# A change to a kernel

A Trainium2 kernel in raw Bass. Each change is traced through the code before it is run; then its result is given, and at the end why.

## The inputs

From the reference program:

~~~python
D_MODEL = 1024
BATCH = 1
SEQ = 256
DEPTH = 1
HEAD_DIM = 64
ATTN_GROUPS = ((128, 1), (512, 4), (2048, 16))
N_GROUPS = len(ATTN_GROUPS)
ATTN_HEADS_PER_GROUP = 4
ATTN_GROUP_WIDTH = ATTN_HEADS_PER_GROUP * HEAD_DIM
Q_BLOCK = 128
ROPE_THETA = 10000.0
RWKV_HEADS = 8
RWKV_WIDTH = RWKV_HEADS * HEAD_DIM
DECAY_LORA = 32
ICLR_LORA = 32
GATE_LORA = 96
RWKV_GN_EPS = 64e-5
D_FF = 4 * D_MODEL
PLE_DIM = 256
NORM_EPS = 1e-6
ATTN_QKV_COLS = 3 * N_GROUPS * ATTN_GROUP_WIDTH
RWKV_SPLITS = (RWKV_WIDTH, 2 * RWKV_WIDTH, 3 * RWKV_WIDTH,
               3 * RWKV_WIDTH + DECAY_LORA, 3 * RWKV_WIDTH + DECAY_LORA + ICLR_LORA)
RWKV_COLS = 3 * RWKV_WIDTH + DECAY_LORA + ICLR_LORA + GATE_LORA
GATE_COLS = 2 * D_MODEL
IN_COLS = ATTN_QKV_COLS + RWKV_COLS + GATE_COLS
SB_HEADS = 4
DSA_HEADS = 4
NSA_HEADS = 4
BRANCH_WIDTH = 4 * HEAD_DIM
IDX_HEADS = 4
IDX_DIM = 64
DSA_TOPK = 256
CMP_LEN = 32
CMP_STRIDE = 16
CMP_HIDDEN = 128
SEL_LEN = 64
SEL_TOPN = 16
WINDOW = 512
def setup_inputs(seed=0):
    out = dict(first_inputs(seed))
    for name, value in second_inputs(seed + 1).items():
        if name != "x":
            out[name + "_2"] = value
    return out
def setup_inputs(seed=0):
    import zlib
    import numpy as np
    out = dict(_drawn_inputs(seed))
    spreads = {}
    factors = {'rwkv_k_k': 6.16,
     'rwkv_k_a': 3.393,
     'rwkv_ln_w': 3.925,
     'rwkv_ln_b': 4.059,
     'mix_post_norm': 3.843,
     'ffn_pre_norm': 4.05,
     'ffn_post_norm': 4.598,
     'ple_post_norm': 4.829,
     'norm_mix_2': 3.307,
     'cmp_pos_k_2': 8.0,
     'cmp_w1_k_2': 3.588,
     'cmp_w2_k_2': 3.198,
     'cmp_pos_v_2': 6.583,
     'norm_mem_q_2': 8.0,
     'norm_mem_kv_2': 8.0,
     'norm_ffn_2': 2.813}
    for name, (base, spread) in spreads.items():
        noise = np.random.default_rng([zlib.crc32(name.encode()), seed]).standard_normal(out[name].shape)
        drawn = base * np.exp(spread * noise) if base else spread * noise
        out[name] = __import__('jax').numpy.asarray(drawn.astype(out[name].dtype))
    for name, factor in factors.items():
        out[name] = (out[name] * factor).astype(out[name].dtype)
    return out
~~~

## The kernel

This version passes the check below. Parts that the changes do not touch are left out, as marked.

~~~python
from contextlib import ExitStack
import itertools
import math
import numpy as np
import concourse.bass as bass
from concourse import mybir
F32 = mybir.dt.float32
F32R = mybir.dt.float32r
I32 = mybir.dt.int32
ALU = mybir.AluOpType
ACT = mybir.ActivationFunctionType
AX = mybir.AxisListType.X
# ... lines 13 to 35 left out
def shape_constants():
# ... lines 37 to 58 left out
    for n, keep in enumerate([s >= r, s <= r, (r - s) % 4 == 0, ((r - s) % 4 == 0) & (s <= r),
# ... lines 60 to 97 left out
    def up(self, *name, by=1):
        self.n += by
        assert self.value.setdefault(name, self.n) == self.n, (self.handle, name)
        return self.handle
    def land(self, *name):
        return self.up(*name, by=16)
    def at(self, *name):
        assert self.value[name] if Count.known else True, name
        return self, self.value.get(name, 0)
# ... lines 107 to 124 left out
class Turns:
# ... lines 126 to 135 left out
    def alone(self, g):
        while self.go("alone", g):
            pass
# ... lines 139 to 206 left out
def program(nc, A, consts, vecs, pt, out):
    with ExitStack() as ctx:
# ... lines 209 to 213 left out
        PSUM = ctx.enter_context(nc.psum_tensor("psum", [128, 8, 512], F32))
# ... lines 215 to 226 left out
        for n, (off, size) in enumerate(PARTS):
# ... lines 228 to 242 left out
        def rview(off, n):
            size, a, x = min((size, a, m) for m, (x, (a, size)) in enumerate(zip(parts_mem, PARTS)) if a <= off and off + n <= a + size)
# ... lines 245 to 311 left out
        mt = view3(P + 11776, 2, 1024)
# ... lines 313 to 350 left out
        for i, (o_rel, o_acc, o_e, o_et) in enumerate(((P + 11264, P + 30760, P + 25128, P + 25640),
# ... lines 352 to 355 left out
        for i, (o_e, o_et, o_ec, o_etc) in enumerate(((P + 23080, P + 23592, P + 24616, P + 24104),
# ... lines 357 to 423 left out
        ulr = rview3(OU, 8, 256)
        ST = {"st1": Stream("st1", w_in, slots_1, [s for _, s in slots_1], rview3(OR + 2048 * 3, 8, 256), ulr,
                            [rview(OR + 2048 * 4, 2048), rview(OR + 2048 * 1, 2048)]),
              "st2": Stream("st2", w2in, slots_2, [s for _, s in slots_2], rview3(OR + 2048 * 2, 8, 256), ulr,
                            [rview(OR + 2048 * 4, 2048), rview(OR + 2048 * 1, 2048)]),
              "ff": Stream("ff", None, slots_f, [s for _, s in slots_f], None, None,
                           [rview(P + 24064, 2048), rview(P + 26112, 2048)], rview(P + 19968, 4096)),
              "fn": Stream("fn", None, slots_n, [s for _, s in slots_n], None, None,
                           [rview(P + 21504, 2048), rview(P + 23552, 2048)], rview(P + 17408, 4096))}
        HEAD = {"ff": (2, plan_f), "in2": (2, plan_2), "fn": (1, plan_n)}
        DOWN = {"dn1": (A["w_ff_out"][0], hid1, 32, P + 3072, P + 19968), "dn2": (A["w_ffn_out_2"][0], hid2, 22, P + 3072, P + 17408)}
        WO = {"wo1": (A["w_out"][0], [P + 15360 + 2048 * n for n in range(4)], mHi, mLo),
# ... lines 436 to 442 stand in the diff
        x_in = [count("x_in0"), count("x_in1")]
        id_in, vec_in, const_in, lora_in, pt_in, xr_in, mem_in, cw2_in, out_done = [
            count(n) for n in ("id_in", "vec_in", "const_in", "lora_in", "pt_in", "xr_in", "mem_in", "cw2_in", "out_done")]
        w1_in = count("w1_in")
        gain_in = {k: count("gain_" + k) for k in ("ff", "pg", "in2", "fi")}
        slot_in = [count(f"slot_in{n}") for n in range(8)]
        ple_pe, ple_act = count("ple_pe"), count("ple_act")
        seam_pe, seam_act, seam_dve, seam_pool = [count("seam_" + n) for n in ("pe", "act", "dve", "pool")]
        head_pe = count("head_pe")
        z_act, z_dve, z_pool = count("z_act"), count("z_dve"), count("z_pool")
        split_act, split_dve = count("split_act"), count("split_dve")
        main_pe, main_act, main_dve, main_pool = [count("main_" + n) for n in ("pe", "act", "dve", "pool")]
# ... lines 455 to 457 left out
        up_pe, up_act, up_dve = [count("up_" + n) for n in ("pe", "act", "dve")]
# ... lines 459 to 476 left out
        def sync_program(e):
# ... lines 478 to 482 left out
            def load(name, n, pieces, *until):
                for event in tenant[n]:
                    q.wait_ge(*event)
                for j, piece in enumerate(pieces):
# ... lines 487 to 490 left out
            def stream(tag, turn):
                st = ST[tag]
                for j, (pieces, _) in enumerate(st.slots):
                    load((tag, j), turn[j % 3], [cols(*p) for p in pieces], main_pe.at(tag, j, 1))
            def head(tag, W, slots):
                for n, s in enumerate(slots):
                    load((tag, "head", n), s, [cols(W, c0, w, 0, 8, d0, 256) for c0, w, d0 in HEAD[tag][1][n][0]], head_pe.at(tag, n))
            def squares(tag, slots, n0=0):
                W = WO[tag][0]
                for n, s in enumerate(slots, n0):
                    load((tag, n), s, [cols(W, 512 * (n % 2), 512, 4 * (n // 2), 4, 0, 512)], wo_pe.at(tag, "y", 1, 1))
            def down(tag, ring, at):
                W, K = DOWN[tag][0], DOWN[tag][2]
                for n in range(K // 2):
                    load((tag, n), ring[(at + n) % 6], [cols(W, 0, 1024, 2 * n, 2, 0, 1024)], down_pe.at(tag, 1, 2 * n + 1))
            for n in range(2):
                _, src = cols(A["w_ple"][0], 512 * n, 512, 0, 2, 512 * n, 1024)(0)
                e.dma_start(w_ple[:, :, 512 * n:512 * n + 512], src).then_inc(ple_in[n].land("ple"), 16)
            stream("st1", (0, 2, 5))
            tenant[4], tenant[1], tenant[3] = [(main_pe.at("st1", j, 1),) for j in (22, 23, 23)]
# ... lines 511 to 518 stand in the diff
            for tag, name in (("ff", "mix_post_norm"), ("pg", "ffn_post_norm"), ("in2", "ple_post_norm")):
                e.dma_start(gain[tag], A[name].rearrange("a n -> (a n)").partition_broadcast(128)).then_inc(gain_in[tag].land("gain"), 16)
            head("ff", A["w_ff_in"][0], ring[:2])
# ... lines 522 to 528 stand in the diff
            tenant[6] = (seam_dve.at("in2", 1, "pt", 1), seam_act.at("in2", 1, "ps", 1))
            def up2(b, n):
                load((b, 0), n, [cols(A["w_up_2"][0, b], 0, 1024, 0, 2, 0, 1024)], up_pe.at(b, 1, 1))
            for j, (pieces, _) in enumerate(st.slots):
                load(("st2", j), (3, 0, 5)[j % 3], [cols(*p) for p in pieces], main_pe.at("st2", j, 1))
                if j == 1:
                    q.wait_ge(*wo_pe.at("pg", "y", 1, 1))
                    for h, name in enumerate(("cmp_w1_k_2", "cmp_w1_v_2")):
                        for s in range(2):
                            e.dma_start(w1_sb[64 * h:64 * h + 64, 16 * s:16 * s + 16, :],
                                        A[name][0][1024 * s:1024 * s + 1024, :].rearrange("(l d) n -> d l n", d=64)).then_inc(w1_in.land(h, s), 16)
                    for o, name in ((0, "cmp_w2_k_2"), (64, "cmp_w2_k_2"), (128, "cmp_w2_v_2"), (192, "cmp_w2_v_2")):
                        e.dma_start(cw2[:, o:o + 64], A[name][0]).then_inc(cw2_in.land(o), 16)
# ... lines 542 to 547 left out
            squares("wo2", (6,))
            q.wait_ge(*up_dve.at(1, 1, 1))
            e.dma_start(mem_sb, A["mem_2"][0].rearrange("(i p) d -> p i d", p=128)).then_inc(mem_in.land("mem"), 16)
            squares("wo2", (5, 1, 4), 1)
# ... lines 552 to 557 left out
            q.wait_ge(*wo_pe.at("wo2", "y", 1, 1))
            e.dma_start(gain["fi"], A["norm_final_2"].partition_broadcast(128)).then_inc(gain_in["fi"].land("gain"), 16)
            ring = (4, 2, 3, 0, 5, 1)
            head("fn", A["w_ffn_in_2"][0], ring[:1])
            for j, (pieces, _) in enumerate(ST["fn"].slots):
                load(("fn", j), ring[(1 + j) % 6], [cols(A["w_ffn_in_2"][0], *p[1:]) for p in pieces], main_pe.at("fn", j, 1))
            down("dn2", ring, 22)
# ... lines 565 to 569 left out
        def tensor_program(e, turns):
            q = Waits(e)
            free = {b: () for b in range(8)}
            pa, pg = itertools.cycle((2, 3, 4)), itertools.cycle((0, 1))
# ... lines 574 to 595 left out
            def turn_parts(tag, i, x, made):
                for b in range(2):
                    q.wait_ge(*made(i, b))
                    n = turned_bank(tag, i, b)
                    p = bank(n)
                    for c in range(4):
                        t = tr(quarters(p)[:, c, :], x[:, i, 512 * b + 128 * c:512 * b + 128 * c + 128])
                    t.then_inc(wo_pe.up(tag, "t", i, b), 1)
                    free[n] = [wo_dve.at(tag, "tl", i, b)]
                    yield
            def seam(tag, i, at_once=False):
                yield
                if at_once:
                    for _ in turn(tag, i, XN):
                        pass
# ... lines 611 to 620 left out
            def head(tag, banks, freed, late):
                slots, plan = HEAD[tag]
                for i in range(2):
                    for n in range(slots):
# ... lines 625 to 629 left out
                        for j, m in enumerate(plan[n][1]):
# ... lines 631 to 645 left out
            def feature_chunk(st, j, b, widths, freed, late):
# ... lines 647 to 649 left out
                for h, m in enumerate(widths):
# ... lines 651 to 755 left out
            y_read = {"wo1": lambda i, n: [seam_dve.at("ff", i, "pt", n), seam_act.at("ff", i, "ps", n)],
                      "pg": lambda i, n: [seam_act.at("in2", i, "sg", n)], "wo2": lambda i, n: [seam_dve.at("mq", i, "add", n)]}
# ... lines 758 to 774 left out
            def down_first(tag):
                K = DOWN[tag][2]
# ... lines 777 to 780 left out
            def down_second(tag, read):
                K = DOWN[tag][2]
# ... lines 783 to 789 left out
            def down_columns(tag):
                K = DOWN[tag][2]
# ... lines 792 to 800 left out
            def nothing(*_):
                pass
# ... lines 803 to 824 left out
            def qkv():
                for s in range(3, 7):
                    yield from feature_chunk(st1, s, next(pg), plan_z[s][1], z_read(s), nothing)
                yield from token_range(st1, V_AT, 2, 512, lambda i: [main_act.at("v", 0, i)], nothing)
                yield from token_range(st1, V_AT + 2, 1, 256, lambda i: [main_act.at("v", 1, i)], nothing)
# ... lines 830 to 832 left out
            def gate(r, late):
                yield from token_range(st1, GATE_AT[r], 2, 512, lambda i: [main_act.at("g1", r, i)], late)
# ... lines 835 to 837 left out
            rw_bank = itertools.cycle((4, 5, 6, 7))
            def rwkv():
# ... lines 840 to 849 left out
                for h in range(2):
                    bs = [next(rw_bank) for _ in range(2)]
                    os_ = [bank(b) for b in bs]
                    for j in range(2):
                        c = 2 * h + j
                        for n, name in enumerate(("w", "a")):
# ... lines 856 to 859 left out
                    for n, name in enumerate(("w", "a")):
# ... lines 861 to 908 left out
                def turned():
                    for n, (src, event) in enumerate(((A4, "b"), (KM, "kt"))):
# ... lines 911 to 1122 left out
                        free[b] = [rw_dve.at("h", 1)]
                    yield
                def second():
                    received(1)
                    keyed(1, 0)
                    yield
                    keyed(1, 1)
                    yield
                    yield from state(1)
                yield from strict()
                yield from turned()
                yield from chain()
# ... lines 1135 to 1141 stand in the diff
                for i in range(2):
                    for hh in range(2):
                        W = 128 * (i + 1)
                        nb = 3 * (i + 1)
                        bs = [next(pa) for _ in range(i + 2)]
                        for b in bs:
                            bank(b)
                        q.wait_ge(*rope_dve.at("qk", 5, "sum"))
                        def score(par, g, b, o):
                            half = half_rows[par]
                            return mm(PSUM[:, bs[b], o:o + W], qk[half, 2 * g + hh, 128 * i:128 * i + 128], qk[half, 6 + 2 * g + hh, 0:W], True, True)
                        if i == 0:
# ... lines 1154 to 1187 left out
                        q.wait_ge(*main_act.at("v", 1, 1))
# ... lines 1189 to 1200 left out
            def up3(tag, K, ring):
                for i in range(2):
                    a = slice(128 * i, 128 * i + 128)
                    for n in range(2):
                        b = next(ring)
                        p = bank(b)
                        q.wait_ge(*up_dve.at(tag, "o", i if tag == "r" else 1))
                        for k in range(K):
                            q.wait_ge(*up_dve.at(tag, "w", k))
                            c = slice(512 * n, 512 * n + 512)
                            wh, wl = up_wh[tag][k][:, c], up_wl(tag, k)[:, c]
                            mm(p, up_oh[tag][:, k, a], wh, k == 0, False)
                            mm(p, up_oh[tag][:, k, a], wl, False, False)
                            t = mm(p, up_ol[tag][:, k, a], wh, False, k == K - 1)
# ... lines 1215 to 1221 stand in the diff
                for _ in range(4):
                    turns.go("up", ups)
# ... lines 1224 to 1230 stand in the diff
            turns.beside(first_rows, turn_parts("wo1", 1, mt, lambda i, b: up_dve.at("m", i, b)), 1)
            turns.beside(block("wo1", 1, (1, 3)), seam("ff", 0), 9)
            def ff_in(tag):
                yield from head(tag, (0, 1, 2), lambda n: [main_dve.at(tag, n)], nothing)
                n = HEAD[tag][0]
                for j in range(len(ST[tag].slots)):
                    if ST[tag].wide(j):
                        yield from wide_chunk(ST[tag], j, 4 + 2 * (j % 2), [main_dve.at(tag, n + j, "x")])
                    else:
                        yield from feature_chunk(ST[tag], j, (n + j) % 4, [128, 128], [main_dve.at(tag, n + j)], nothing)
            def seam_gate(i):
                yield
                yield from turn_parts("pg", i, H, lambda i, b: seam_dve.at("pg", i, "h", b))
# ... lines 1244 to 1247 left out
            turns.beside(block("pg", 1, (1, 3)), seam("in2", 0), 9)
            st2 = ST["st2"]
            def rotate2(n):
                if n >= 2:
                    m = 1 if n == 6 else 2
                    rotate("in2", n, m, rz2[n % 2][:, 0:m, :])
            def read2(n):
                return [main_act.at("qa", n) if n < 2 else rope_act.at("in2", n)]
            turns.beside(head("in2", (0, 2), read2, lambda n: rotate2(n - 1)), seam("in2", 1, True), 3)
            def main_b():
                for n in range(2, 7):
                    yield from feature_chunk(st2, n - 2, next(pg), plan_2[n][1], read2(n), lambda n=n: rotate2(n - 1))
# ... lines 1260 to 1266 stand in the diff
                    if r == 4:
                        yield from ups[0]
                        yield from ups[1]
            def stick():
                bs = [next(pa2) for _ in range(3)]
                p0, p1 = [bank(b) for b in bs[:2]], bank(bs[2])
                q.wait_ge(*main_act.at("qa", 1))
                def last(par):
                    for hh in range(2):
                        o = 256 * par + 128 * hh
                        t = mm(p1[:, o:o + 128], QA[half_rows[par], 2 + hh, 128:256], QA[half_rows[par], hh, 128:256], True, True)
                    return t
# ... lines 1279 to 1314 left out
                for i in range(2):
                    q.wait_ge(*main_act.at("vt2", i))
# ... lines 1317 to 1448 left out
            for _ in range(2):
                turns.go("up", ups[2])
            turns.go("up", ups[2])
            rows = turn_parts("wo2", 0, mt2, lambda i, b: up_dve.at(2, i, b))
            turns.go("rows", rows)
            turns.alone(ups[2])
            turns.alone(rows)
            def fill():
                yield from turn_parts("wo2", 1, mt2, lambda i, b: up_dve.at(2, i, b))
                yield
            def two_norms():
                rows = seam("mq", 0)
                next(rows)
# ... lines 1462 to 1466 left out
                yield from rows
            first_rows = block("wo2", 0, (0, 2))
# ... lines 1469 to 1471 left out
            turns.beside(block("wo2", 1, (1, 3)), two_norms(), 3)
# ... lines 1473 to 1491 left out
            pm = [itertools.cycle((2, 3, 4)), itertools.cycle((5, 6, 7))]
# ... lines 1493 to 1561 left out
        def scalar_program(e, turns):
            q = Waits(e)
            pa, pg = itertools.cycle((2, 3, 4)), itertools.cycle((0, 1))
# ... lines 1565 to 1581 left out
            def turn_parts(tag, i):
                for b in range(2):
                    n = turned_bank(tag, i, b)
                    q.wait_ge(*wo_pe.at(tag, "t", i, b))
                    act(WO[tag][2][:, 4 * b:4 * b + 4, 128 * i:128 * i + 128], quarters(bank(n)), ACT.Identity,
                        scale=1.0 if tag == "pg" else 0.5).then_inc(wo_act.up(tag, "th", i, b), 1)
                    yield
# ... lines 1589 to 1627 left out
            def feature_chunk(st, j, widths, read):
                steps = 1 + len(widths)
                for n in range(steps):
# ... lines 1631 to 1648 left out
            def split_wo(tag, n, *events):
                whole, hi = slot(held(tag, n)), rview(WO[tag][1][n], 2048)
                q.wait_ge(*landed(tag, n))
                for event in events:
                    q.wait_ge(*event)
                for h in range(2):
                    c = slice(1024 * h, 1024 * h + 1024)
                    copy(hi[:, c], whole[:, c]).then_inc(wo_act.up(tag, "hi", n, h), 1)
# ... lines 1657 to 1672 left out
            for n, (o, name) in enumerate(((lo[0:32, 0:512], "rwkv_w2"), (lo[32:64, 0:512], "rwkv_a2"), (lo[0:96, 512:1024], "rwkv_g2"))):
# ... lines 1674 to 1695 left out
            def z_read(s, b):
# ... lines 1697 to 1701 left out
                for n, (p, j, m) in enumerate(pieces):
# ... lines 1703 to 1715 left out
            def qkv():
# ... lines 1717 to 1719 left out
                def read_v(r, w):
                    return lambda i, p: copy(vtok[:, i, 512 * r:512 * r + w], p[:, 0:w]).then_inc(main_act.up("v", r, i), 1)
# ... lines 1722 to 1726 left out
            def gate(r):
                def read(i, p):
                    if r < 2:
                        q.wait_ge(*rw_pe.at("X21"))
                    act(gates_sb[:, i, 512 * r:512 * r + 512], p, ACT.Tanh, scale=0.5).then_inc(main_act.up("g1", r, i), 1)
# ... lines 1732 to 1735 left out
            rw_bank = itertools.cycle((4, 5, 6, 7))
# ... lines 1737 to 1876 left out
            def attention():
# ... lines 1878 to 1903 left out
                over = at_pe.at("o", 1, 1)
                up_rows("a", 0, 2, at_act.at("o", 1, 1))
                yield
                for k in range(2):
                    up_columns("a", k, over)
                    yield
                up_rows("r", 0, 1, over, rw_dve.at("o", 0))
                yield
                for k in range(2):
                    up_columns("r", k, over)
                    yield
            def up_columns(tag, k, over):
                q.wait_ge(*landed(tag, k // 2))
                q.wait_ge(*over)
# ... lines 1918 to 1925 left out
                    yield
            def up_a():
                for n in range(4):
                    if n < 2:
                        up_columns("r", 2 + n, at_pe.at("o", 1, 1))
                    yield
            ups = up_a()
            over = [rw_dve.at("o", 1), rw_pe.at("yt", 1)]
            def rwkv_up():
                for n in range(4):
                    next(rw_bank)
                    if n == 0:
# ... lines 1938 to 1943 stand in the diff
                yield from turns.paired(gates(), attention())
                for _ in range(4):
                    turns.go("up", ups)
# ... lines 1947 to 1955 stand in the diff
            def seam(tag, i, banks):
                for n in range(2):
                    q.wait_ge(*wo_pe.at("wo1", "y", i, n))
                    post_square(tag, i, n, bank(banks[n]))
                halves_square(tag, i, "h")
                for _ in range(3):
                    yield
            first_rows = block()
            for _ in range(3):
                turns.go("wo", first_rows)
            turns.beside(first_rows, turn_parts("wo1", 1), 1)
            turns.beside(block(), seam("ff", 0, (0, 2)), 9)
            def relu2(n, b):
                if n >= 2:
                    q.wait_ge(*main_dve.at("ff", n - 2))
                act(rl[n % 2], halves(bank(b)), ACT.Relu).then_inc(main_act.up("ff", n), 1)
            def swiglu(n, b):
                if n >= 2:
                    q.wait_ge(*main_dve.at("fn", n - 2))
                act(sl[n % 2], bank(b)[:, 0:256], ACT.Sigmoid).then_inc(main_act.up("fn", n), 1)
            def low_sum(tag, n, b):
                if n >= HEAD[tag][0] + 3:
                    q.wait_ge(*main_dve.at(tag, n - 2, "x"))
                copy(rh[n % 2], PSUM[:, b:b + 2, 256:512]).then_inc(main_act.up(tag, n, "x"), 1)
            def swiglu_wide(n, b):
# ... lines 1981 to 1983 left out
                act(sl[n % 2], rl[n % 2][:, 0, :], ACT.Sigmoid).then_inc(main_act.up("fn", n), 1)
# ... lines 1985 to 2000 left out
            def seam_gate(i):
# ... lines 2002 to 2004 left out
                for n in ((0, 1, 2), (3,))[i]:
                    split_wo("pg", n)
                yield
                yield from turn_parts("pg", i)
# ... lines 2009 to 2035 left out
            def read2(n, b):
                if n < 2:
                    copy(QA[:, 2 * n:2 * n + 2, :], halves(bank(b))).then_inc(main_act.up("qa", n), 1)
# ... lines 2039 to 2042 left out
            def read_vt(i, p):
                copy(vt[:, i, 0:256], p[:, 0:256])
                act(g12[:, 12 * i:12 * i + 12], p[:, 448:460], ACT.Tanh, scale=0.5).then_inc(main_act.up("vt2", i), 1)
            def main_b():
                for n in range(2, 7):
                    b = next(pg)
                    yield from feature_chunk(st2, n - 2, plan_2[n][1], lambda: read2(n, b))
                    if n == 6:
                        q.wait_ge(*rope_pool.at("in2", 5))
                        for m, half in enumerate(half_rows[::-1]):
# ... lines 2053 to 2057 left out
            pa2 = itertools.cycle((2, 3, 4))
# ... lines 2059 to 2065 left out
            ups = [up_0(), up_steps(), up_steps()]
            def gate_parts(r, n):
# ... lines 2068 to 2073 left out
                if (r, n) == (5, 4):
                    split_wo("wo2", 0, stick_act.at("o"), up_pe.at(0, 1, 1))
                if (r, n) == (5, 6):
                    up_rows(2, 0, 2, up_pe.at(0, 1, 1), *attended(2))
            def gates_main():
                for r in range(6):
                    def read(i, p):
                        if r >= 2:
                            q.wait_ge(*cmp_pe.at("w1", 3, 1))
                        act(half_of(gate2[r // 2], i, r % 2), p, ACT.Tanh, scale=0.5).then_inc(main_act.up("g2", r, i), 1)
                    for n, _ in enumerate(token_range(st2, 7 + 2 * r, 2, read)):
                        gate_parts(r, n)
                        yield
                    if r == 4:
                        yield from ups[0]
                        yield from ups[1]
# ... lines 2090 to 2177 left out
            split_wo("wo2", 1, up_pe.at(1, 1, 1))
            for _ in range(2):
                turns.go("up", ups[2])
            turns.go("up", ups[2])
            rows = turn_parts("wo2", 0)
            turns.go("rows", rows)
            turns.alone(ups[2])
            turns.alone(rows)
            split_wo("wo2", 2, *everything)
            split_wo("wo2", 3)
            def fill():
                yield from turn_parts("wo2", 1)
# ... lines 2190 to 2201 left out
            def two_norms():
                rows = seam_add("mq", 0)
                next(rows)
                for _ in range(7):
                    yield
                yield from rows
# ... lines 2208 to 2216 left out
            pm = [itertools.cycle((2, 3, 4)), itertools.cycle((5, 6, 7))]
# ... lines 2218 to 2257 left out
        def vector_program(e, turns):
            q = Waits(e)
            pa, pg = itertools.cycle((2, 3, 4)), itertools.cycle((0, 1))
# ... lines 2261 to 2282 left out
            def nothing(*_):
                pass
# ... lines 2285 to 2289 left out
            def post_norm(tag, i, rows, h, hsrc, between=nothing):
                ss, rs = norm_ss[tag, i][:, 0:2], norm_ss[tag, i][:, 2:3]
                if 0 in rows:
                    gained(tag, i, 0, rows[0])
# ... lines 2294 to 2298 left out
                if 1 in rows:
                    gained(tag, i, 1, rows[1])
# ... lines 2301 to 2316 left out
            def turn_parts(tag, i):
                a = slice(128 * i, 128 * i + 128)
                for b in range(2):
                    n = turned_bank(tag, i, b)
                    q.wait_ge(*wo_act.at(tag, "th", i, b))
                    stt(WO[tag][3][:, 4 * b:4 * b + 4, a], quarters(bank(n)), 1.0 if tag == "pg" else 0.5,
                        WO[tag][2][:, 4 * b:4 * b + 4, a].bitcast(F32), ALU.mult, ALU.subtract) \
                        .then_inc(wo_dve.up(tag, "tl", i, b), 1)
                    yield
# ... lines 2326 to 2381 left out
            def split_wo(tag, n, parts=(0, 1)):
                whole, hi, lo_ = slot(held(tag, n)), rview(WO[tag][1][n], 2048), rview(slot_at(held(tag, n)), 2048)
                for h in parts:
                    c = slice(1024 * h, 1024 * h + 1024)
                    q.wait_ge(*wo_act.at(tag, "hi", n, h))
                    tt(lo_[:, c], whole[:, c], hi[:, c].bitcast(F32), ALU.subtract).then_inc(wo_dve.up(tag, "lo", n, h), 1)
# ... lines 2388 to 2411 left out
            def z_read(s):
                pieces = [(64, 0, 1), (96, 1, 1)] if s == 0 else [(128, 0, 2)]
                for n, (p, j, m) in enumerate(pieces):
# ... lines 2415 to 2446 left out
            rw_bank = itertools.cycle((4, 5, 6, 7))
            def rwkv():
# ... lines 2449 to 2555 left out
                def strict():
# ... lines 2557 to 2560 left out
                    for i in range(2):
                        for p in range(2):
# ... lines 2563 to 2565 left out
                            for n, (x, r) in enumerate(((XA4[i], lower), (XB4[i], upper))):
                                e.copy_predicated(x[r, :, p, :], rep(first_sub[r], 4).bitcast(I32), quarters(o[r, 256:512])) \
                                    .then_inc(rw_dve.up("xl", i, p, n), 1)
                    for i in range(2):
                        q.wait_ge(*rw_dve.at("ls", i, 1))
                        for g, (x, r, w) in enumerate(((XA[i], lower, upper), (XB[i], upper, lower))):
# ... lines 2572 to 2612 left out
                        e.tensor_copy(TL[i][lower], o[half_rows[1 - i]]).then_inc(rw_dve.up("S", i), 1)
# ... lines 2614 to 2637 left out
                    yield
                def second():
                    received(1)
                    keyed(1, 0)
                    yield
                    keyed(1, 1)
                    yield
                    yield from state(1)
                yield from strict()
                yield from turned()
                yield from chain()
                yield from state(0)
                yield from turns.paired(second(), normed(0))
# ... lines 2651 to 2658 stand in the diff
                ma = const(C_MA, 768)
                yield
                yield
                for i in range(2):
                    for hh in range(2):
                        W, nb = 128 * (i + 1), 3 * (i + 1)
                        bs = [bank(next(pa)) for _ in range(i + 2)]
                        for par in range(2):
                            sm = at_sm[par]
                            nm, den, rden = sm_at[par]
                            q.wait_ge(*at_pe.at("s", i, hh, par))
                            if i == 0:
# ... lines 2671 to 2677 left out
                            for n, (ps, mask, dst) in enumerate(pieces):
# ... lines 2679 to 2703 left out
                    up_columns("a", k)
                    yield
                up_rows("r", 0, 1)
                yield
                up_columns("r", 0)
                yield
            def up_columns(tag, k):
                c = slice(1024 * (k % 2), 1024 * (k % 2) + 1024)
                q.wait_ge(*up_act.at(tag, "w", k))
                tt(up_wl(tag, k), slot(held(tag, k // 2))[:, c], up_wh[tag][k].bitcast(F32), ALU.subtract).then_inc(up_dve.up(tag, "w", k), 1)
            def up_rows(tag, i, n):
                a = slice(128 * i, 128 * (i + n))
# ... lines 2716 to 2726 stand in the diff
                    for n in range(2):
                        p = bank(next(ring))
                        q.wait_ge(*up_pe.at(tag, i, n))
                        for event in events:
                            q.wait_ge(*event)
                        read(i, n, p)
                        yield
            def read_a(i, n, p):
                stt(half_of(mt, i, n), half_of(gates_sb, i, n), 1.0, p, ALU.add, ALU.mult).then_inc(up_dve.up("a", i, n), 1)
            def read_r(i, n, p):
                x = tm[2 * i + n]
                stt(x, half_of(gates_sb, i, 2 + n), 1.0, p, ALU.add, ALU.mult).then_inc(up_dve.up("r", i, n), 1)
                q.wait_ge(*up_dve.at("a", i, n))
                q.wait_ge(*up_dve.at("r", i, n))
                tt(half_of(mt, i, n), half_of(mt, i, n), x, ALU.add).then_inc(up_dve.up("m", i, n), 1)
            ups = up_a()
            def fills():
                yield from qkv()
                yield from turns.paired(gates(), attention())
                for _ in range(4):
                    turns.go("up", ups)
# ... lines 2748 to 2756 stand in the diff
            def seam(tag, i):
                q.wait_ge(*xr_in.at("xr"))
                post_norm(tag, i, {n: bank((0, 2, 1, 3)[2 * i + n]) for n in range(i, 2)}, H, xr)
                norm(tag, i, H[:, i, :], XN[:, i, :])
                if i == 0:
                    gained(tag, 1, 0, bank(1))
                yield
                yield from turn(tag, i, "ffn_pre_norm", uT)
                if i == 1:
                    split_u(ST[tag], tag, 0)
            first_rows = block()
            for _ in range(3):
                turns.go("wo", first_rows)
            turns.beside(first_rows, turn_parts("wo1", 1), 1)
            turns.beside(block(), seam("ff", 0), 9)
            def relu2(n, b):
                q.wait_ge(*main_act.at("ff", n))
                tt(hid1[:, 2 * n:2 * n + 2, :], halves(bank(b)), rl[n % 2], ALU.mult).then_inc(main_dve.up("ff", n), 1)
            def sums(tag, n, b):
                if n >= 2:
                    q.wait_ge(*main_dve.at(tag, n - 2))
                q.wait_ge(*main_act.at(tag, n, "x"))
# ... lines 2779 to 2783 left out
            def swiglu_wide(n, b):
                if n < 22:
                    sums("fn", n, b)
                if n - 1 > HEAD["fn"][0]:
                    m = n - 1
                    s, x = sl[m % 2], rl[m % 2]
                    q.wait_ge(*main_act.at("fn", m))
# ... lines 2791 to 2793 left out
            def swiglu(n, b):
                p, s = bank(b), sl[n % 2]
                q.wait_ge(*main_act.at("fn", n))
# ... lines 2797 to 2815 left out
            def seam_gate(i):
                rows = {n: bank((0, 2, 1, 3)[2 * i + n]) for n in range(2)}
                if i == 0:
                    post_norm("pg", 0, rows, H, H)
                    for n in range(3):
                        split_wo("pg", n)
                else:
                    post_norm("pg", 1, rows, H, H, lambda h: split_wo("pg", 3, () if h else (0, 1)))
                yield
                yield from turn_parts("pg", i)
# ... lines 2826 to 2857 left out
            def read_vt(i, p):
                if i == 0:
                    q.wait_ge(*rope_pool.at("in2", 5))
                    for m, half in enumerate(half_rows):
# ... lines 2862 to 2864 left out
                q.wait_ge(*main_act.at("vt2", i))
# ... lines 2866 to 2876 left out
            pa2 = itertools.cycle((2, 3, 4))
            def read_up2(b):
                def read(i, n, p):
                    m, g = half_of(mt2, i, n), half_of(gate2[b], i, n)
                    stt(g, g, 1.0, p, ALU.add, ALU.mult).then_inc(up_dve.up(b, i, n, *(["read"] if b else [])), 1)
                    if b:
                        q.wait_ge(*up_dve.at(b, i, n, "read"))
                        q.wait_ge(*up_dve.at(b - 1, i, n))
                        tt(m, m, g, ALU.add).then_inc(up_dve.up(b, i, n), 1)
                return read
            def up_0(reads):
                for n in range(4):
                    if n in (1, 2):
                        up_columns(1, n - 1)
                    if n == 3:
                        up_rows(1, 0, 2)
                    next(reads)
                    yield
            def gate_parts(r, n):
                if r in (4, 5) and n in (3, 4):
                    up_columns(2 * (r - 4), n - 3)
                if r in (4, 5) and n == 7:
                    up_rows(2 * (r - 4), 0, 2)
# ... lines 2900 to 2906 stand in the diff
                        gate_parts(r, n)
                        yield
                    if r == 4:
                        yield from up_0(ups[0])
                        yield from ups[1]
            def stick():
                st = const(C_ST, 384)
                p0, p1 = [bank(next(pa2)) for _ in range(2)], bank(next(pa2))
                for par in range(2):
                    q.wait_ge(*stick_pe.at("s", par))
                    stt(z4[:, par::2, 0:256], halves(p0[par]), 0.125, rep(st[:, 0:256], 2), ALU.mult, ALU.add) \
                        .then_inc(stick_dve.up("z", par, 0), 1)
                q.wait_ge(*stick_pe.at("s", 2))
# ... lines 2920 to 3074 left out
            for _ in range(2):
                turns.go("up", ups[2])
            split_wo("wo2", 1)
            turns.go("up", ups[2])
            rows = later()
            turns.go("rows", rows)
            turns.alone(ups[2])
            turns.alone(rows)
            split_wo("wo2", 2)
            split_wo("wo2", 3)
            for _ in turn_parts("wo2", 0):
                pass
            def fill():
                yield from turn_parts("wo2", 1)
# ... lines 3089 to 3102 left out
            def two_norms():
                rows = seam_add("mq", 0, lambda n: wo_pe.at("wo2", "y", 0, n), (0, 2), "norm_mem_q_2")
                next(rows)
# ... lines 3106 to 3110 left out
                yield from rows
# ... lines 3112 to 3115 left out
            turns.beside(product(), seam_add("mq", 1, lambda n: wo_pe.at("wo2", "y", 1, n), (1, 3), "norm_mem_q_2"), 2)
            turns.alone(product())
            pm = [itertools.cycle((2, 3, 4)), itertools.cycle((5, 6, 7))]
# ... lines 3119 to 3179 left out
        def gpsimd_program(e, turns):
# ... lines 3181 to 3218 left out
            def steps(n):
                for _ in range(n):
                    yield
            def nothing(*_):
                pass
# ... lines 3224 to 3230 left out
            for _ in range(2):
                turns.alone(steps(2))
# ... lines 3233 to 3248 left out
            def rwkv():
# ... lines 3250 to 3253 left out
                yield from steps(3)
# ... lines 3255 to 3261 left out
                yield from steps(13)
                def normed(i):
                    yield from steps(2)
                    var = gn[i][1]
                    q.wait_ge(*rw_dve.at("v2", i))
                    tt(var, var, mh.broadcast_to([128, 8]), ALU.pow).then_inc(rw_pool.up("v", i), 1)
                    yield
                    yield from steps(4)
                q.wait_ge(*rw_pool.at("h0"))
                q.wait_ge(*rw_dve.at("kt"))
                for i in range(2):
                    e.memset(UA[i][half_rows[1]], 0.0).then_inc(rw_pool.up("ua", i), 1)
                    q.wait_ge(*rw_pool.at("ua", i))
# ... lines 3275 to 3281 stand in the diff
            def fills():
                yield from qkv()
                yield from turns.paired(gates(), attention())
                for _ in range(4):
                    turns.go("up", ups)
# ... lines 3287 to 3293 stand in the diff
                root(tag, i, "nr", "nm", 4)
                yield from steps(3)
            first_rows = steps(11)
            for _ in range(3):
                turns.go("wo", first_rows)
            turns.beside(first_rows, steps(2), 1)
            turns.beside(steps(11), seam("ff", 0, True), 9)
            def ff_in(tag):
                st = ST[tag]
                yield from head(tag, st, nothing, nothing)
                for j in range(len(st.slots)):
                    yield from feature_chunk(st, j, [128, 128], nothing, nothing)
            def seam_gate(i):
                root("pg", i, "pr", "pm", 2)
                yield from steps(3)
            turns.beside(ff_in("ff"), seam("ff", 1, True), 2)
            turns.beside(steps(4), seam_gate(0), 2)
            turns.beside(steps(11), seam_gate(1), 8)
            turns.beside(steps(11), seam("in2", 0, True), 9)
# ... lines 3313 to 3326 left out
            ups = [steps(4) for _ in range(3)]
            def gates_main():
                for r in range(6):
                    yield from token_range(st2, 7 + 2 * r, 2, nothing)
                    if r == 4:
                        yield from ups[0]
                        yield from ups[1]
            def nsa_keys():
# ... lines 3335 to 3342 left out
                yield from steps(3)
                yield steps(9), steps(9)
            turns.drive(gates_main(), nsa_keys(), steps(9), steps(9), steps(8))
            for _ in range(2):
                turns.go("up", ups[2])
            turns.go("up", ups[2])
            rows = steps(2)
            turns.go("rows", rows)
            turns.alone(ups[2])
            turns.alone(rows)
            def fill():
                yield from steps(2)
# ... lines 3355 to 3357 left out
            def two_norms():
                rows = seam("mq", 0, False)
                next(rows)
                yield from steps(7)
                yield from rows
            first_rows = steps(11)
# ... lines 3364 to 3366 left out
            turns.beside(steps(11), two_norms(), 3)
            turns.beside(steps(4), seam("mq", 1, False), 2)
            turns.alone(steps(4))
            sides = [steps(3), steps(3)]
# ... lines 3371 to 3373 left out
            turns.alone(steps(2))
            turns.beside(steps(2), seam("fn", 0, False), 99)
            turns.beside(ff_in("fn"), seam("fn", 1, False), 1)
            root("fi", 0, "nr", "nm", 4)
            turns.alone(steps(4))
# ... lines 3379 to 3387 left out
        for f, turns in zip((gpsimd_program, scalar_program, tensor_program, vector_program), logs):
            f(Blank(), turns)
        for turns in logs:
# ... lines 3391 to 3437 left out
~~~

## The check

Each version is built for the chip and then run in the instruction-level simulator with its race detector on. The run must end, and the outputs must be finite and agree with the reference within bounds. A version can fail by a data race, a semaphore race, a deadlock, NaN or inf, wrong values, a read of memory that it has not written, or a refusal by the build. The simulator fills memory that was never written with NaN and refuses most reads of bytes that still belong to an earlier tile.

## Change 1, to the kernel above

~~~diff
--- before.py
+++ after.py
@@ -436,7 +436,7 @@
               "pg": (A["w_ple_gate"][0], [P + 11776, P + 13824, P + 15872, P + 3072], gh, gl),
               "wo2": (A["w_out_2"][0], [P + 26152, P + 28200, P + 19968, P + 17920], m2Hi, m2Lo)}
         def turned_bank(tag, i, b):
-            return {"wo1": (5, 6, 7, 5), "pg": (5, 6, 7, 5), "wo2": (5, 6, 7, 4)}[tag][2 * i + b]
+            return {"wo1": (5, 6, 7, 4), "pg": (5, 6, 7, 5), "wo2": (5, 6, 7, 4)}[tag][2 * i + b]
         def order_1():
             return itertools.chain("msmmmsmmmsmmmsmsm", "msmsm" * 8, "msmsmms", "mms" * 10, "ms" * 4, "mms" * 7, "ms", "mms" * 4, "ms" * 2, "m" * 14, itertools.cycle("ms"))
         ple_in = [count("ple_in0"), count("ple_in1")]
@@ -511,8 +511,8 @@
             load(("a", 0), 0, [cols(A["w_attn_up"][0], 0, 1024, 0, 2, 0, 1024)], up_pe.at("a", 1, 1))
             for k in range(2):
                 load(("r", k), (2, 4)[k], [cols(A["w_rwkv_up"][0], 0, 1024, 2 * k, 2, 0, 1024)], up_pe.at("r", 1, 1))
-            squares("wo1", (3, 5, 1, 2))
-            ring = (0, 4, 3, 5, 2, 1)
+            squares("wo1", (3, 5, 1, 0))
+            ring = (2, 4, 3, 5, 0, 1)
             q.wait_ge(*rw_dve.at("o", 1))
             e.dma_start(xr, x_d).then_inc(xr_in.land("xr"), 16)
             q.wait_ge(*up_dve.at("m", 1, 1))
@@ -522,7 +522,7 @@
             for j, (pieces, _) in enumerate(ST["ff"].slots):
                 load(("ff", j), ring[(2 + j) % 6], [cols(A["w_ff_in"][0], *p[1:]) for p in pieces], main_pe.at("ff", j, 1))
             down("dn1", ring, 16)
-            squares("pg", (3, 5, 2, 0))
+            squares("pg", (3, 5, 0, 2))
             head("in2", w2in, (4, 1))
             st = ST["st2"]
             tenant[7] = (stick_act.at("o"),)
@@ -1135,7 +1135,12 @@
                 yield from state(0)
                 yield from turns.paired(second(), normed(0))
                 yield from normed(1)
-                yield from up3("r", 4, rw_bank)
+                rows = up3("r", 4, rw_bank)
+                for n in range(4):
+                    if n == 3:
+                        yield from turn_parts("wo1", 0, mt, lambda i, b: up_dve.at("m", i, b))
+                    next(rows)
+                    yield
             def attention():
                 yield
                 yield
@@ -1215,7 +1220,7 @@
                         t.then_inc(up_pe.up(tag, i, n), 1)
                         free[b] = [up_dve.at(tag, i, n, *(["read"] if tag in (1, 2) else []))]
                         yield
-            ups = up3("a", 2, pg)
+            ups = up3("a", 2, iter((1, 2, 3, 0)))
             def fills():
                 yield from qkv()
                 yield from turns.paired(gates(), attention())
@@ -1224,7 +1229,6 @@
                     yield
             turns.mix(fills(), rwkv(), order_1())
             turns.alone(ups)
-            turns.alone(turn_parts("wo1", 0, mt, lambda i, b: up_dve.at("m", i, b)))
             first_rows = block("wo1", 0, (0, 2))
             for _ in range(3):
                 turns.go("wo", first_rows)
@@ -1260,7 +1264,7 @@
                 yield from token_range(st2, 5, 2, 464, lambda i: [main_act.at("vt2", i), main_dve.at("vt2", i)], lambda: rotate2(6))
             turns.alone(main_b())
             pa2 = itertools.cycle((2, 3, 4))
-            ups = [up3(0, 2, itertools.cycle((5, 0, 1))), up3(1, 2, itertools.cycle((0, 1, 5))), up3(2, 2, itertools.cycle((5, 3, 4, 1)))]
+            ups = [up3(0, 2, itertools.cycle((5, 1, 0))), up3(1, 2, itertools.cycle((1, 0, 5))), up3(2, 2, itertools.cycle((5, 3, 4, 1)))]
             def gates_main():
                 for r in range(6):
                     yield from token_range(st2, 7 + 2 * r, 2, 512, lambda i, r=r: [main_act.at("g2", r, i)], nothing)
@@ -1938,6 +1942,11 @@
                         up_rows("r", 1, 1, rw_dve.at("o", 1))
                     if n < 2:
                         split_wo("wo1", n, *over)
+                    if n == 2:
+                        for m in (2, 3):
+                            split_wo("wo1", m, *over)
+                    if n == 3:
+                        yield from turn_parts("wo1", 0)
                     yield
             def fills():
                 yield from qkv()
@@ -1947,9 +1956,6 @@
                     yield
             turns.mix(fills(), rwkv(), order_1())
             turns.alone(ups)
-            turns.alone(turn_parts("wo1", 0))
-            for n in (2, 3):
-                split_wo("wo1", n, *over)
             def block():
                 for _ in range(8 + 3):
                     yield
@@ -2651,8 +2657,17 @@
                 yield from normed(1)
                 yield from rwkv_up()
             def rwkv_up():
+                reads_a = up("a", [main_act.at("g1", 1, 1)], read_a, iter((1, 2, 3, 0)))
+                reads_r = up("r", [main_act.at("g1", 3, 1)], read_r, rw_bank)
                 up_rows("r", 1, 1)
-                for n, _ in enumerate(up("r", [main_act.at("g1", 3, 1)], read_r, rw_bank)):
+                next(reads_a)
+                for n in range(4):
+                    if n < 3:
+                        next(reads_a)
+                    if n == 3:
+                        yield
+                        yield
+                    next(reads_r)
                     split_wo("wo1", n // 2, (n % 2,))
                     yield
             def attention():
@@ -2716,11 +2731,9 @@
                 q.wait_ge(*up_act.at(tag, "o", i + n - 1))
                 tt(up_ol[tag][:, :, a], up_o[tag][:, :, a], up_oh[tag][:, :, a].bitcast(F32), ALU.subtract).then_inc(up_dve.up(tag, "o", i + n - 1), 1)
             def up_a():
-                reads = up("a", [main_act.at("g1", 1, 1)], read_a)
                 for n in range(4):
                     if n < 3:
                         up_columns("r", 1 + n)
-                    next(reads)
                     yield
             def up(tag, events, read, ring=pg):
                 for i in range(2):
@@ -2748,9 +2761,10 @@
                     yield
             turns.mix(fills(), rwkv(), order_1())
             turns.alone(ups)
-            turns.alone(turn_parts("wo1", 0))
             for n in (2, 3):
                 split_wo("wo1", n)
+            for _ in turn_parts("wo1", 0):
+                pass
             def block():
                 for _ in range(8 + 3):
                     yield
@@ -2900,7 +2914,7 @@
                 if (r, n) == (5, 5):
                     split_wo("wo2", 0)
             ups = [up(b, [main_act.at("g2", 2 * b + 1, 1)], read_up2(b),
-                      itertools.cycle(((5, 0, 1), (0, 1, 5), (5, 3, 4, 1))[b])) for b in range(3)]
+                      itertools.cycle(((5, 1, 0), (1, 0, 5), (5, 3, 4, 1))[b])) for b in range(3)]
             def gates_main():
                 for r in range(6):
                     for n, _ in enumerate(token_range(st2, 7 + 2 * r, 2, nothing, nothing)):
@@ -3275,7 +3289,7 @@
                 yield from steps(1 + 2 + 12 + 3)
                 yield from turns.paired(steps(5), normed(0))
                 yield from normed(1)
-                yield from steps(4)
+                yield from steps(6)
             def attention():
                 yield from steps(25 + 7)
             ups = steps(4)
@@ -3287,7 +3301,6 @@
                     yield
             turns.mix(fills(), rwkv(), order_1())
             turns.alone(ups)
-            turns.alone(steps(2))
             def seam(tag, i, post, more=3):
                 if post:
                     root(tag, i, "pr", "pm", 2)
~~~

### Trace

1. Hunks in order.
 - `turned_bank`: "wo1" (i=1, b=1) goes from PSUM bank 5 to 4.
 - sync: `squares("wo1", ...)` takes slots 3,5,1,0 instead of 3,5,1,2. The ff ring becomes (2,4,3,5,0,1), and "pg" takes 3,5,0,2.
 - tensor: `turn_parts("wo1", 0)` moves between r(1,0) and r(1,1). "a" rows use banks 1,2,3,0. Second-half rings 0 and 1 exchange banks 0 and 1.
 - scalar: splits 2,3 and `turn_parts("wo1", 0)` move into `rwkv_up`.
 - vector: the "a" reads move from `up_a` to `rwkv_up`; `turn_parts("wo1", 0)` comes after splits 2,3. Rings match tensor.
 - gpsimd: 4 steps become 6, and `steps(2)` goes.

2. Turn counts at the end of rwkv. Tensor: four `next(rows)` yields plus two from `turn_parts` gives 6. Scalar: four yields plus two at n == 3 gives 6. Vector: four plus two explicit yields gives 6. Gpsimd: `steps(6)`. The removed `turns.alone(...)` of two steps is gone from all four programs. Vector's later `for _ in turn_parts(...)` takes no turn. The logs agree.

3. Generator counts for "a". Vector pulls one read before the loop and one each at n=0,1,2, so a(0,0), a(0,1), a(1,0), a(1,1). Banks are 1,2,3,0 on both engines from `iter((1, 2, 3, 0))`. No fifth `next` occurs on vector. On tensor `turns.alone(ups)` ends the generator, and `next` on the iterator happens only four times. The shared `pg` cycle loses four draws on both; its period is 2, so its phase is unchanged.

4. Can vector's moved wait for a(0,0) hang? In the passing code, vector's r(0,0) read waits `up_pe.at("r", 0, 0)`, and that matmul waits `up_dve.at("r", "w", 3)`, which vector increments in `up_a` at n=2 (`up_columns("r", 1 + n)`). Vector issues in order, so ups 0,1,2 already preceded the r(0,0) read. Tensor follows the same turns, so a(0,0), a(0,1), a(1,0) are issued before r(0,0). `order_1` never has two "s" in a row, so the fourth "up" turn falls before r(0,1), if "m" is the fills. It is then ahead of the moved transposes.

5. Tensor waits of the moved transposes. `turn_parts` waits `up_dve.at("m", 0, b)`. Vector makes m(0,0) in read_r(0,0) and m(0,1) in read_r(0,1), at n=0 and n=1. Before read_r(0,1) vector needs a(0,0), a(0,1), a(1,0) and split wo1 0 half 0, whose "hi" scalar makes at its n=0. None needs r(1,1). `read_r` also waits `up_dve.at("a", i, n)`, earlier in the same queue. This chain ends.

6. Banks of the transposes: 5 and 6. The r rows draw four consecutive entries of `rw_bank` (4..7). If they are 4,5,6,7, banks 5 and 6 are freed by reads r(0,1) and r(1,0), both before the n=3 turn, and r(1,1) takes 7. If r(1,1) drew 5 or 6 it would wait for `wo_dve.at("wo1", "tl", ...)`, which vector makes only after reading r(1,1), a deadlock. The draws before are mostly in omitted lines. The printed initial loop draws 4 in all, a whole period, but the phase stays unproved.

7. Bank 4 for wo1 (1,1). Tensor sets `free[n] = [wo_dve.at(tag, "tl", i, b)]`; scalar and vector use the same `turned_bank`. Bank 5 is still held by part (0,0) until vector's late read; 4 was freed by an r read. The later wide chunk on 4 goes through that free table. Seems consistent.

8. Slot 0 for wo1 3. Scalar splits 2,3 at n=2, before the transposes. Split 3 waits for the load, which waits for slot 0's tenant, `up_pe.at("a", 1, 1)`. With old slot 2 it would have been `up_pe.at("r", 1, 1)`, and could block scalar's turn. Tensor's a(1,1) is issued ahead by step 4, on bank 0 freed by scalar's gate reads. The load can finish.

9. Bank hazard for "a": banks 2 and 3 belonged to attention's `pa`. Tensor's `bank(b)` draws on `free`, and after use `free[b] = [up_dve.at(tag, i, n)]`. The following `block("wo1", 0, (0, 2))` uses 0 and 2 and must wait for a(1,1) and a(0,1) reads, both in vector's queue before its splits 2,3. No circle.

10. Waits lost with removed blocks. Scalar's old turn waited `wo_pe.at("wo1", "t", ...)` after r(1,1) in tensor's queue, and matmuls complete in program order per the Trainium skill's TensorE page. So writes of hi 2,3 (P+19456 to P+23552) and of mHi used to follow every r matmul. Now they precede r(1,1): hi 2,3 with only `over` (`rw_dve o 1`, `rw_pe yt 1`) and the landings, mHi with its wait on `wo_pe.at("wo1", "t", ...)`, which is now ahead of r(1,1) in tensor's queue. If those bytes overlapped `up_wh["r"]`, `up_oh["r"]` or `up_ol["r"]`, a race would follow. The same applies to xr, whose DMA no longer stands behind the r(1,1) wait in sync's queue, though it keeps `rw_dve.at("o", 1)`. Those addresses are left out. hi 0,1 were already written during the r rows under the same `over`, which supports no more than their own 4096 words.

11. Does vector's late turn read correct data? It waits `wo_act.at(tag, "th", i, b)`; the banks stay held by `free`. Scalar's "th" and its mHi are complete by then. mLo is written later than before relative to r(1,1), so it is safer than mHi.

12. Ring exchange. ff head takes slots 2 and 4, whose tenants are r 0 and r 1, both waited through `tenant`. wo1 3 in slot 0 frees with the other wo1 slots. Down loads and "pg" use the same 0/2 exchange, and `held` is looked up by name. Slot 0 in st2 then waits for "pg" n=2, with the same event as n=3. Closed by `for event in tenant[n]`.

13. Second-half rings. Tensor: 5,1,0,5 then 1,0,5,1. Vector has the same tuples. Scalar and gpsimd read none of these. Gates continue on `pg` with waits from `free`; every read occurs in the matching turn. No mismatch.

14. Legality: no new operand shape or engine appears; only order, bank indices and slots move. Semaphores count in issue order per owner: "a" and "r" increments on `up_dve` change order, but `value` is recorded by name, so waits follow. A changed order could trip the assertion `self.value.setdefault(name, self.n) == self.n` only if a dry run and the real one differed, which they do not.

15. Weighing: turns, names, banks and slots match across the engines, and the slot exchange removes the one visible circle. The riskiest access is scalar's early write of mHi and hi 2,3 before r(1,1); the printed lines guard it with `split_wo("wo1", m, *over)`, while mHi relies on hidden addresses. The forecast is a pass, with a data race there, then a deadlock through `rw_bank` phase, as the alternatives.

Verdict before the run: it passes the check (chance of passing: 66 in 100).

### Result

The version passed the check.

## Why change 1 passed

A near version failed with a data race:

~~~text
PsumBankConflict: PSUM bank conflict (core 0): DVE READ(psum) and the earlier PE WRITE(psum) both use PSUM bank 0, partitions 0-31, and nothing orders them: the earlier instruction is PE instruction #3882 and engine DVE is only synchronized with PE instructions through #3876.
Prior Instruction I-6043 :  PE Matmult out=[dt.float32@psum_set:[[4096, 128], [1, 512]]] in=[dt.float32r@parts24_set+1576:[[4096, 128], [1, 512]], dt.float32r@parts14_set+384:[[1536, 128], [1, 128]]] start_tensor_calc=False stop_tensor_calc=True tile_size=(128, 128) tile_position=(0, 0)  update:S[up_pe]++1
[cut]
~~~

From that version to this one:

~~~diff
--- before.py
+++ after.py
@@ -2915,5 +2915,5 @@
                     split_wo("wo2", 0)
             ups = [up(b, [main_act.at("g2", 2 * b + 1, 1)], read_up2(b),
-                      itertools.cycle(((5, 0, 1), (0, 1, 5), (5, 3, 4, 1))[b])) for b in range(3)]
+                      itertools.cycle(((5, 1, 0), (1, 0, 5), (5, 3, 4, 1))[b])) for b in range(3)]
             def gates_main():
                 for r in range(6):
~~~

The most fragile point the near run exposes is that PSUM banks are chosen by separate code on each engine. Tensor draws from `itertools.cycle((5, 1, 0))` and `itertools.cycle((1, 0, 5))`, giving 5,1,0,5 and 1,0,5,1. Vector's `q.wait_ge(*up_pe.at(tag, i, n))` names the row block, not the bank, so it protects `bank(next(ring))` only if the rings match. This version's `((5, 1, 0), (1, 0, 5), (5, 3, 4, 1))[b]` matches.

The near version kept `((5, 0, 1), (0, 1, 5), (5, 3, 4, 1))[b]` on vector. For b = 0, vector waits for the second block, written to bank 1, but reads bank 0, which the third block writes. With K = 2 a block has 2 x 3 = 6 matmuls, and the message gives 3882 - 3876 = 6: DVE is synchronized one block too early. For b = 1 the first read shows the same gap. The message names neither block, so the b = 0 pair is only likely.

The rule, that the read must be ordered after that bank's write, comes from the message; the Trainium skill's PSUM page also asks for semaphore guards by bank. The old passing kernel was protected because both engines used the same old tuples.

On a chip. No chip run of this version is shown, and a pass in the simulator leaves that open.

The trace in hindsight. The forecast was right. Step 13 decided the point the near run tests: "Vector has the same tuples", with tensor's sequences counted correctly. One statement is false. Step 15: "the slot exchange removes the one visible circle". With slot 2, scalar's split 3 would wait for r(1,1), but no printed wait of r(1,1) needs a scalar increment from split 3 or later; that is a stall, not a circle (not run). Step 6 rested on the unseen `rw_bank` phase, step 10 on unseen addresses, step 4 on "if "m" is the fills". The pass settles these for the simulator only: no deadlock, no reported race from the early mHi, hi 2,3 or xr writes.

To carry over. When a change reorders a PSUM bank ring, write out the bank sequence of the producing and the consuming engine for every tag, and compare them block by block. A semaphore wait named after the block does not check which bank is then read.
